# A change to a kernel

A Trainium2 kernel in Tile for eight cores. Each change is traced through the code before it is run; then its result is given, and at the end why.

## The inputs

From the reference program:

~~~python
D_MODEL = 1024
BATCH = 1
SEQ = 256
DEPTH = 2
N_MIXERS = 2
N_MEM = 256
HEAD_DIM = 64
MIX_WIDTH = D_MODEL
MEM_HEADS = 4
MEM_WIDTH = MEM_HEADS * HEAD_DIM
TOK_WIDTH = MIX_WIDTH - MEM_WIDTH
DIFF_HEADS = TOK_WIDTH // (2 * HEAD_DIM)
DIFF_V_DIM = 2 * HEAD_DIM
DIFF_WIDTH = DIFF_HEADS * DIFF_V_DIM
QK_A = DIFF_HEADS * 2 * HEAD_DIM
WIN_Q_HEADS = TOK_WIDTH // HEAD_DIM
WIN_GROUP = 3
WIN_KV_HEADS = WIN_Q_HEADS // WIN_GROUP
WIN_Q_WIDTH = WIN_Q_HEADS * HEAD_DIM
WIN_KV_WIDTH = WIN_KV_HEADS * HEAD_DIM
WIN_WIDTH = WIN_Q_WIDTH
WINDOW = 128
BLOCK = 128
D_FF = 2816
A_IN = 2 * QK_A + DIFF_WIDTH + MEM_WIDTH
B_IN = WIN_Q_WIDTH + 2 * WIN_KV_WIDTH + MEM_WIDTH
N_A = (DEPTH + 1) // 2
N_B = DEPTH // 2
DN_ALPHA = (2 * DEPTH) ** 0.25
DN_BETA = (8 * DEPTH) ** -0.25
LN_EPS = 1e-5
NEG = -1e30
kernel_name = 'hybrid_diffattn_swa_gqa_memory_macaron_deepnorm'
~~~

The reference program's inputs, by name, type and shape, before any split over the cores:

~~~text
x: bfloat16 [1, 256, 1024]
mem: bfloat16 [1, 256, 1024]
ffn1_w13: bfloat16 [2, 1024, 5632]
ffn1_w2: bfloat16 [2, 2816, 1024]
ln1_g: bfloat16 [2, 1024]
ln1_b: bfloat16 [2, 1024]
w_mem_kv: bfloat16 [2, 1024, 512]
w_out: bfloat16 [2, 1024, 1024]
ln2_g: bfloat16 [2, 1024]
ln2_b: bfloat16 [2, 1024]
ffn2_w13: bfloat16 [2, 1024, 5632]
ffn2_w2: bfloat16 [2, 2816, 1024]
ln3_g: bfloat16 [2, 1024]
ln3_b: bfloat16 [2, 1024]
a_w_in: bfloat16 [1, 1024, 2560]
a_lambda_q1: bfloat16 [1, 64]
a_lambda_k1: bfloat16 [1, 64]
a_lambda_q2: bfloat16 [1, 64]
a_lambda_k2: bfloat16 [1, 64]
a_subln_g: bfloat16 [1, 128]
b_w_in: bfloat16 [1, 1024, 1536]
b_sink: bfloat16 [1, 12]
~~~

## The kernel

This version passes the check below.

~~~python
import math
import numpy as np
import ml_dtypes
import concourse.bass as bass
from concourse import mybir
ALU = mybir.AluOpType
AF = mybir.ActivationFunctionType
BF = mybir.dt.bfloat16
F32 = mybir.dt.float32
FR = mybir.dt.float32r
HF = mybir.dt.float16
I32 = mybir.dt.int32
PE = mybir.EngineType.PE
D = 1024
FF = 2816
FS = FF // 8
ALPHA = 4.0 ** 0.25
EPS = 1e-5
EPS_LN = EPS / (ALPHA * ALPHA)
NEG = -1e30
RS = (1.87661680, -1.25213725, 0.375520646)
G8 = [list(range(8))]
def input_shard_spec():
    ax = ("core_a", "core_b", "hbm")
    return {"ffn1_w2": (None, ax, None), "ffn2_w2": (None, ax, None), "w_out": (None, ax, None)}
def _slopes(n):
    return 2.0 ** (-8.0 * np.arange(1, n + 1) / n)
def _const_table():
    t = np.zeros((8, 128, 8), np.float32)
    sa, sb = _slopes(6), _slopes(12)
    for c in range(8):
        unit = c < 6
        t[c, :, 0] = 1.0 if unit else 0.0
        t[c, :, 1] = 0.0 if unit else 1.0
        t[c, :, 2] = -8.0 * sa[c] if unit else 0.0
        t[c, :, 3] = -8.0 * sb[2 * c] if unit else 0.0
        t[c, :, 4] = -8.0 * sb[2 * c + 1] if unit else 0.0
        t[c, :, 5] = NEG if unit else 0.0
        t[c, :, 6] = EPS if unit else 1.0
    return t
def kernel(tc, ins, outs):
    nc = tc.nc
    ve, sc, gp, sy = nc.vector, nc.scalar, nc.gpsimd, nc.sync
    last = {}
    class pe:
        @staticmethod
        def matmul(*a, **k):
            last["pe"] = nc.tensor.matmul(*a, **k)
        @staticmethod
        def transpose(*a, **k):
            last["pe"] = nc.tensor.transpose(*a, **k)
    pid = nc.partition_id()
    is_mem = (pid + 2) // 8
    ctab = nc.inline_tensor(_const_table(), name="core_table")
    ident_d = nc.inline_tensor(np.eye(128).astype(ml_dtypes.bfloat16), name="ident_tab")
    from contextlib import ExitStack
    sc.preload_act_table_set("exp_and_others")
    es = ExitStack()
    with es:
        wp = es.enter_context(tc.sbuf_pool(name="w", bufs=1))
        wk = es.enter_context(tc.sbuf_pool(name="wk", bufs=2))
        pp = es.enter_context(tc.psum_pool(name="pp", bufs=1))
        def T(shape, dt, name):
            return wp.tile(shape, dt, name=name)
        es.enter_context(tc.manual_schedule())
        def dep(ins_, key):
            tc.add_manual_dep(ins_.ins, last[key].ins.name, mybir.DependencyInfo(mybir.DependencyClass.Sync, mybir.DependencyReason.DATA), reason="pace")
        x_nat = wp.tile([128, 2, D], BF, name="x_nat", tag="nat", bufs=1)
        sy.dma_start(out=x_nat[:, 0, :], in_=ins["x"][0, 0:128, :])
        ident = T([128, 128], BF, "ident")
        sc.dma_start(out=ident[:], in_=ident_d[:, :])
        cst = T([128, 8], F32, "cst")
        rows = T([128, 128], BF, "rows")
        lamv = T([128, 4, 64], BF, "lamv")
        sinkt = T([128, 16], BF, "sinkt")
        w13 = {}
        w2 = {}
        def load_ffn(l, n, kp):
            src = ins[f"ffn{n}_w13"]
            t = wp.tile([128, 8, 768], BF, name=f"w13_{l}{n}", tag="w13", bufs=3)
            gp.memset(t[:, :, 352:384], 0.0)
            gp.memset(t[:, :, 736:768], 0.0)
            w13[l, n] = t
            u = wp.tile([128, 3, D], BF, name=f"w2_{l}{n}", tag="w2", bufs=3)
            w2[l, n] = u
            for k0 in range(0, 8, kp):
                for j in range(2):
                    s = src[l, 128 * k0:128 * (k0 + kp), bass.ds(pid * FS + j * FF, FS)]
                    yield sy.dma_start(out=t[:, k0:k0 + kp, 384 * j:384 * j + FS], in_=s.rearrange("(k p) f -> p k f", p=128))
            s = ins[f"ffn{n}_w2"]
            yield sy.dma_start(out=u[:, 0:2, :], in_=s[l, 0:256, :].rearrange("(k p) d -> p k d", p=128))
            yield sy.dma_start(out=u[0:96, 2, :], in_=s[l, 256:352, :])
        def cols(src2d, off, n, out):
            return sy.dma_start(out=out, in_=src2d[:, bass.ds(off, n)].rearrange("(k p) f -> p k f", p=128))
        ffn0_loads = load_ffn(0, 1, 2)
        for _ in range(8):
            next(ffn0_loads)
        sy.dma_start(out=x_nat[:, 1, :], in_=ins["x"][0, 128:256, :])
        for _ in ffn0_loads:
            pass
        gb_names = ["ln1_g", "ln2_g", "ln3_g", "ln1_b", "ln2_b", "ln3_b"]
        gp.memset(rows[:], 0.0)
        for i, nm in enumerate(gb_names):
            sy.dma_start(out=rows[16 * i:16 * i + 16, :], in_=ins[nm][:, :].rearrange("l (c p) -> (l c) p", p=128))
        sy.dma_start(out=rows[96:97, :], in_=ins["a_subln_g"][:, :])
        sy.dma_start(out=cst[:], in_=ctab[bass.ds(pid, 1), :, :].rearrange("o p f -> (o p) f"))
        wb, wob = {}, {}
        def load_mix(l):
            par = pid % 2
            src = ins["a_w_in" if l == 0 else "b_w_in"][0]
            q = wp.tile([128, 8, 128], BF, name=f"wq{l}", tag="wq", bufs=2)
            kv = [wp.tile([128, 8, 128], BF, name=f"w{c}{l}", tag=f"w{c}", bufs=2) for c in "kv"]
            wob[l] = wp.tile([128, D], BF, name=f"wob{l}", tag="wob", bufs=2)
            wb[l] = (q, *kv)
            offs = (pid * 128 + 768, pid * 128 + 1536) if l == 0 else ((pid // 3) * 128 + 768, (pid // 3) * 128 + 1024)
            yield cols(src, pid * 128 + is_mem * (1536 if l == 0 else 512), 128, q[:])
            with tc.If(pid < 6) as br:
                for t, o in zip(kv, offs):
                    cols(src, o, 128, t[:])
            with br.Else():
                for t, o in zip(kv, (par * 128, par * 128 + 256)):
                    cols(ins["w_mem_kv"][l], o, 128, t[:])
            yield None
            yield sy.dma_start(out=wob[l][:], in_=ins["w_out"][l, :, :])
        def conv_mix(l):
            a = [pid % 3 // 2, ((pid + pid // 6) % 3 + 1) // 2]
            q, *kv = wb[l]
            ts = [q]
            for t in kv:
                n = wp.tile([128, 8, 128], BF, name="wx", bufs=2)
                for s in range(2):
                    gp.tensor_copy(n[:, :, 64 * s:64 * s + 64], t[:, :, bass.ds(a[s] * 64, 64)])
                ts.append(n)
            wb[l] = ts
        mem_nat = T([128, 2, D], BF, "mem_nat")
        for h in range(2):
            sy.dma_start(out=mem_nat[:, h, :], in_=ins["mem"][0, 128 * h:128 * h + 128, :])
        for i, nm in enumerate(["a_lambda_q1", "a_lambda_k1", "a_lambda_q2", "a_lambda_k2"]):
            sy.dma_start(out=lamv[:, i, :], in_=ins[nm][0:1, :].broadcast_to([128, 64]))
        gp.memset(sinkt[:], NEG)
        sy.dma_start(out=sinkt[:, 0:12], in_=ins["b_sink"][0:1, :].broadcast_to([128, 12]))
        def later():
            yield from load_mix(0)
            yield from load_ffn(0, 2, 4)
            yield from load_ffn(1, 1, 4)
            yield from load_mix(1)
            yield from load_ffn(1, 2, 4)
        later_it = later()
        def bulk(n):
            for _ in range(n):
                d = next(later_it, 0)
                if d not in (0, None) and "pe" in last:
                    dep(d, "pe")
        identh = T([128, 128], HF, "identh")
        onef = T([128, 128], F32, "onef")
        ones = T([128, 128], FR, "ones")
        ones128 = T([128, 128], FR, "ones128")
        dist = T([128, 2, 256], F32, "dist")
        biasA = T([128, 2, 256], F32, "biasA")
        biasB = [T([128, 2, 256], F32, f"biasB{s}") for s in range(2)]
        def consts1():
            gp.memset(onef[:], 1.0)
            gp.tensor_copy(identh[:], ident[:])
            ve.tensor_scalar(ones[:], onef[:], 1.0 / 1024.0, None, ALU.mult)
            ve.tensor_scalar(ones128[:], onef[:], 1.0 / 128.0, None, ALU.mult)
            gp.iota(dist[:], pattern=[[128, 2], [-1, 256]], base=0, channel_multiplier=1, allow_small_or_imprecise_dtypes=True)
            ve.scalar_tensor_tensor(dist[:], dist[:], -1.0, dist[:], ALU.mult, ALU.max)
            for l in range(2):
                for b in range(2):
                    gp.memset(vm[l, b][:], 0.0)
                    gp.tensor_copy(v01[l, b][:], vm[l, b][:])
        def consts2():
            ve.tensor_scalar(biasA[:], dist[:], cst[:, 2:3], None, ALU.mult)
        def consts3():
            maskw = wk.tile([128, 2, 256], F32, name="maskw", tag="Sb", bufs=2)
            ve.tensor_scalar(maskw[:], dist[:], 128.5, cst[:, 5:6], ALU.is_gt, ALU.mult)
            for s in range(2):
                ve.scalar_tensor_tensor(biasB[s][:], dist[:], cst[:, 3 + s:4 + s], maskw[:], ALU.mult, ALU.add)
        def PS(shape, dt, tag, bufs):
            return pp.tile(shape, dt, name=tag, tag=tag, bufs=bufs)
        xT0 = [T([128, 8, 128], BF, f"xT{h}") for h in range(2)]
        xor_cur = [T([128, 16, 8], BF, f"xo_i{h}") for h in range(2)]
        wz = T([128, 512], BF, "wz")
        ve.memset(wz[:], 0.0)
        def fill(n):
            ps = PS([128, 512], F32, "m", 1)
            for _ in range(n):
                nc.tensor.matmul(ps[:], wz[:, 0:128], wz[:], start=True, stop=True)
        def x_T(h):
            ps = PS([128, 8, 128], BF, "y", 2)
            for k in range(8):
                pe.transpose(ps[:, k, :], x_nat[:, h, 128 * k:128 * k + 128], ident[:])
            (ve.tensor_copy if h == 0 else sc.copy)(xT0[h][:], ps[:])
            ve.tensor_copy(xor_cur[h][:].rearrange("p t m -> p m t"), xT0[h][:, :, bass.ds(pid * 16, 16)])
            yield
        gb = T([128, 97], F32, "gb")
        def prep_gb():
            gbps = PS([128, 97], BF, "m", 1)
            pe.transpose(gbps[:], rows[0:97, :], ident[0:97, 0:97])
            ve.tensor_copy(gb[:], gbps[:])
        def g_of(n, l):
            return gb[:, (n - 1) * 16 + l * 8:(n - 1) * 16 + l * 8 + 8]
        def b_of(n, l):
            return gb[:, 48 + (n - 1) * 16 + l * 8:48 + (n - 1) * 16 + l * 8 + 8]
        gA = T([128, 1], F32, "gA")
        nls = T([128, 1], F32, "nls")
        nsink = T([128, 2], F32, "nsink")
        psink = T([128, 2], F32, "psink")
        memT = T([128, 8, 256], BF, "memT")
        def prep_small():
            lam_init = 0.8 - 0.6 * math.exp(0.0)
            ve.tensor_scalar(gA[:], gb[:, 96:97], 1.0 - lam_init, None, ALU.mult)
            ve.tensor_scalar(gA[:], gA[:], cst[:, 0:1], cst[:, 1:2], ALU.mult, ALU.add)
            lp = T([128, 2, 64], F32, "lp")
            lsum = T([128, 2], F32, "lsum")
            lamt = T([128, 1], F32, "lamt")
            for i in range(2):
                ve.tensor_tensor(lp[:, i, :], lamv[:, 2 * i, :], lamv[:, 2 * i + 1, :], ALU.mult)
            ve.tensor_reduce(lsum[:], lp[:], mybir.AxisListType.X, ALU.add)
            lex = T([128, 2], F32, "lex")
            sc.activation(lex[:], lsum[:], AF.Exp)
            ve.tensor_tensor(lamt[:], lex[:, 1:2], lex[:, 0:1], ALU.subtract)
            ve.tensor_scalar(lamt[:], lamt[:], lam_init, None, ALU.subtract)
            ve.tensor_tensor(nls[:], lamt[:], cst[:, 0:1], ALU.mult)
            ve.tensor_copy(psink[:], sinkt[:, bass.ds(pid * 2, 2)])
            ve.tensor_scalar(nsink[:], psink[:], -1.0, None, ALU.mult)
        def prep_mem():
            for h in range(2):
                ps = PS([128, 8, 128], BF, "m", 1)
                for k in range(8):
                    pe.transpose(ps[:, k, :], mem_nat[:, h, 128 * k:128 * k + 128], ident[:])
                sc.copy(memT[:, :, 128 * h:128 * h + 128], ps[:])
                yield
        km, vm, v01 = {}, {}, {}
        for l in range(2):
            for b in range(2):
                vm[l, b] = T([128, 2, 128], F32, f"vm{l}{b}")
                v01[l, b] = T([128, 2, 128], FR, f"v01_{l}{b}")
        def mem_kv(l):
            ps = PS([128, 256], F32, "gu", 3)
            for k in range(8):
                pe.matmul(ps[:], wb[l][1][:, k, :], memT[:, k, :], start=k == 0, stop=k == 7)
            km[l] = T([128, 256], F32, f"km{l}")
            sc.activation(km[l][:], ps[:], AF.Copy, scale=cst[:, 1:2])
            for b in range(2):
                ps = PS([128, 128], F32, "gu", 3)
                for k in range(8):
                    pe.matmul(ps[:], memT[:, k, 128 * b:128 * b + 128], wb[l][2][:, k, :], start=k == 0, stop=k == 7)
                t = vm[l, b]
                ve.tensor_scalar(t[:, 0, 0:64], ps[:, 0:64], cst[:, 1:2], None, ALU.mult)
                ve.tensor_scalar(t[:, 1, 64:128], ps[:, 64:128], cst[:, 1:2], None, ALU.mult)
        NST = 6
        rz, xg = {}, {}
        for i in range(3):
            for h in range(2):
                rz[i, h] = rz[i + 3, h] = T([128, 8, 16, 8], BF, f"rz{i}{h}")
                xg[i, h] = xg[i + 3, h] = T([128, 8, 16, 8], HF, f"xg{i}{h}")
        ofin = [T([16, D], BF, f"ofin{h}") for h in range(2)]
        og = [T([128, D], BF, f"og{h}") for h in range(2)]
        shared = [t[:] for t in (*[rz[i, h] for i in range(3) for h in range(2)], *[xg[i, h] for i in range(3) for h in range(2)], *og)]
        cc = es.enter_context(tc.collective(replica_groups=G8, shared_outs=shared, sems=24))
        sem_next = iter(range(24))
        def a2a(dst, src):
            s = cc.sems[next(sem_next)]
            inc = cc.remote_dma_broadcast_einops(dst[:].rearrange("p r t m -> p r (t m)"), src[:].rearrange("p r t m -> p r (t m)"), remote_sem=s, rearrange="R p S f -> S p R f")
            cc.wait_inc(s, inc, acquire=[dst[:]])
        def ag(dst, src):
            s = cc.sems[next(sem_next)]
            inc = cc.remote_dma_broadcast_einops(dst[:].rearrange("p r t m -> p r (t m)"), src[:].rearrange("p t m -> p (t m)"), remote_sem=s, repeat="R p f -> S p R f")
            cc.wait_inc(s, inc, acquire=[dst[:]])
        def xmov(i):
            if i < 0:
                return lambda h, k: xT0[h][:, k, :]
            return lambda h, k: xg[i, h][:].rearrange("p r t m -> p (r t) m")[:, :, k]
        def evac_y(i, h, ps2, scale):
            stg = wk.tile([128, 8, 16, 8], BF, name="stg")
            for j in range(2):
                dst = stg[:].rearrange("p r t m -> p m (r t)")[:, 4 * j:4 * j + 4, :]
                if j == 1:
                    sc.activation(dst, ps2[j][:], AF.Copy, scale=scale)
                else:
                    ve.tensor_scalar(dst, ps2[j][:], scale, None, ALU.mult)
            a2a(rz[i, h], stg)
        def ffn(i, l, n, h, kouter=False):
            mov = xmov(i - 1)
            W, U = w13[l, n], w2[l, n]
            hT = wk.tile([128, 3, 128], BF, name="hT")
            gus = [PS([128, 2, 128], F32, "gu", 3) for f in range(3)]
            def elem(f):
                e = wk.tile([128, 128], F32, name="e", bufs=4)
                sc.activation(e[:], gus[f][:, 0, :], AF.Tanh, scale=0.5)
                ve.scalar_tensor_tensor(e[:], e[:], 1.0, gus[f][:, 0, :], ALU.add, ALU.mult)
                ve.tensor_tensor(hT[:, f, :], e[:], gus[f][:, 1, :], ALU.mult)
            if kouter:
                for k in range(8):
                    for f in range(3):
                        for j in range(2):
                            pe.matmul(gus[f][:, j, :], W[:, k, 384 * j + 128 * f:384 * j + 128 * f + 128], mov(h, k), start=k == 0 and j == 0, stop=k == 7 and j == 1)
                for f in range(3):
                    elem(f)
                    yield
            else:
                for f in range(3):
                    for j in range(2):
                        for k in range(8):
                            pe.matmul(gus[f][:, j, :], W[:, k, 384 * j + 128 * f:384 * j + 128 * f + 128], mov(h, k), start=k == 0, stop=k == 7)
                    elem(f)
                    yield
            ys = [PS([128, 4, 128], F32, "y", 2) for _ in range(2)]
            for f in range(3):
                r = 128 if f < 2 else 96
                for m in range(8):
                    pe.matmul(ys[m // 4][:, m % 4, :], U[0:r, f, 128 * m:128 * m + 128], hT[0:r, f, :], start=f == 0 and m % 4 == 0, stop=f == 2 and m % 4 == 3)
                if f == 1:
                    yield
            evac_y(i, h, ys, 0.25 / ALPHA)
            yield
        def ln(i, l, n, h):
            z = PS([128, 128], F32, "z", 2)
            for s in range(8):
                pe.matmul(z[:], ident[:], rz[i, h][:, s, :, :].rearrange("p t m -> p (t m)"), start=s == 0, stop=False)
            pe.matmul(z[:], ident[:], xor_cur[h][:].rearrange("p t m -> p (t m)"), start=False, stop=True)
            zz = wk.tile([128, 2, 16, 8], FR, name="zz")
            z3 = z[:].rearrange("p (t m) -> p t m", m=8)
            sc.activation(zz[:, 1], z3, AF.Square)
            sc.copy(zz[:, 0], z3)
            yield
            st = PS([128, 2, 16, 8], F32, "z", 2)
            pe.matmul(st[:].rearrange("p a t m -> p (a t m)"), ones[:], zz[:].rearrange("p a t m -> p (a t m)"), start=True, stop=True)
            mv = wk.tile([128, 2, 16], F32, name="mv")
            ve.tensor_reduce(mv[:], st[:], mybir.AxisListType.X, ALU.add)
            mean = mv[:, 0, :]
            rstd = wk.tile([128, 16], F32, name="rstd")
            y2 = wk.tile([128, 16], F32, name="y2")
            var = wk.tile([128, 16], F32, name="var")
            c = wk.tile([128, 16, 8], F32, name="cz")
            p2 = wk.tile([128, 16], F32, name="p2")
            bc = lambda t: t.unsqueeze(2).broadcast_to([128, 16, 8])
            ve.tensor_tensor(y2[:], mean, mean, ALU.mult)
            ve.tensor_tensor(c[:], z3, bc(mean), ALU.subtract)
            ve.scalar_tensor_tensor(var[:], mv[:, 1, :], EPS_LN, y2[:], ALU.add, ALU.subtract)
            ve.tensor_tensor(c[:], c[:], g_of(n, l).unsqueeze(1).broadcast_to([128, 16, 8]), ALU.mult)
            ve.tensor_scalar(rstd[:].bitcast(I32), var[:].bitcast(I32), -0.5, float(0x5F3759DF), ALU.mult, ALU.add)
            ve.tensor_tensor(y2[:], rstd[:], rstd[:], ALU.mult)
            ve.tensor_tensor(c[:], c[:], bc(rstd[:]), ALU.mult)
            ve.tensor_tensor(y2[:], y2[:], var[:], ALU.mult)
            ve.tensor_scalar(p2[:], y2[:], RS[2], RS[1], ALU.mult, ALU.add)
            ve.tensor_tensor(p2[:], p2[:], y2[:], ALU.mult)
            ve.scalar_tensor_tensor(c[:], bc(p2[:]), RS[0], c[:], ALU.add, ALU.mult)
            bb = b_of(n, l).unsqueeze(1).broadcast_to([128, 16, 8])
            xb = T([128, 16, 8], HF, f"xb{i}{h}")
            ve.tensor_tensor(xb[:], c[:], bb, ALU.add)
            if i < NST - 1:
                ag(xg[i, h], xb)
            xor_cur[h] = xb
            yield
        qT = {l: T([128, 256], FR, f"qT{l}") for l in range(2)}
        kT = {l: T([128, 256], FR, f"kT{l}") for l in range(2)}
        def proj(i, l, h):
            mov = xmov(i - 1)
            hs = slice(128 * h, 128 * h + 128)
            for j, dst in ((1, kT[l]), (0, qT[l])):
                ps = PS([128, 128], F32, "gu", 3)
                for k in range(8):
                    pe.matmul(ps[:], wb[l][j][:, k, :], mov(h, k), start=k == 0, stop=k == 7)
                if j == 0:
                    sc.copy(dst[:, hs], ps[:])
                else:
                    ve.scalar_tensor_tensor(dst[:, hs], ps[:], cst[:, 0:1], km[l][:, hs], ALU.mult, ALU.add)
                yield
            ps = PS([128, 128], F32, "gu", 3)
            for k in range(8):
                pe.matmul(ps[:], mov(h, k), wb[l][2][:, k, :], start=k == 0, stop=k == 7)
            v = v01[l, h]
            if l == 0:
                ve.scalar_tensor_tensor(v[:, 0, :], ps[:], cst[:, 0:1], vm[l, h][:, 0, :], ALU.mult, ALU.add)
                ve.scalar_tensor_tensor(v[:, 1, :], ps[:], nls[:, 0:1], vm[l, h][:, 1, :], ALU.mult, ALU.add)
            else:
                for s in range(2):
                    cs = slice(64 * s, 64 * s + 64)
                    ve.scalar_tensor_tensor(v[:, s, cs], ps[:, cs], cst[:, 0:1], vm[l, h][:, s, cs], ALU.mult, ALU.add)
            yield
        def attn(i, l, h):
            hs = slice(128 * h, 128 * h + 128)
            nm = wk.tile([128, 2], F32, name="nm")
            sm = wk.tile([128, 2], F32, name="sm")
            P = wk.tile([128, 2, 256], HF, name="P")
            Sb = wk.tile([128, 2, 256], F32, name="Sb", tag="Sb", bufs=2)
            for s in range(2):
                ss = slice(64 * s, 64 * s + 64)
                S = PS([128, 256], F32, "gu", 3)
                pe.matmul(S[:], qT[l][ss, hs], kT[l][ss, :], start=True, stop=True)
                bias = biasA[:, h, :] if l == 0 else biasB[s][:, h, :]
                init = 3e38 if l == 0 else nsink[:, s:s + 1]
                ve.tensor_tensor_reduce(Sb[:, s, :], S[:], bias, -0.125, init, ALU.add, ALU.min, nm[:, s:s + 1])
                sc.activation(P[:, s, :], Sb[:, s, :], AF.Exp, bias=nm[:, s:s + 1], scale=-1.0, accum_out=sm[:, s:s + 1])
            if l == 1:
                sk = wk.tile([128, 2], F32, name="sk")
                for s in range(2):
                    sc.activation(sk[:, s:s + 1], psink[:, s:s + 1], AF.Exp, bias=nm[:, s:s + 1])
                ve.tensor_tensor(sm[:], sm[:], sk[:], ALU.add)
            rc = wk.tile([128, 2], F32, name="rc")
            ve.reciprocal(rc[:], sm[:])
            dg = wk.tile([128, 2, 128], HF, name="dg")
            for s in range(2):
                ve.tensor_scalar(dg[:, s, :], ident[:], rc[:, s:s + 1], None, ALU.mult)
            yield
            PTs = wk.tile([128, 2, 2, 128], FR, name="PTs")
            for s in range(2):
                PT = PS([128, 2, 128], F32, "gu", 3)
                for kb in range(2):
                    pe.matmul(PT[:, kb, :], P[:, s, 128 * kb:128 * kb + 128], dg[:, s, :], start=True, stop=True)
                (ve.tensor_copy if s == 0 else sc.copy)(PTs[:, s], PT[:])
            yield
            oT = PS([128, 128], F32, "z", 2)
            for s in range(2):
                for kb in range(2):
                    pe.matmul(oT[:], v01[l, kb][:, s, :], PTs[:, s, kb, :], start=s + kb == 0, stop=s + kb == 2)
            of = wk.tile([128, 128], HF, name="of")
            if l == 0:
                sq = wk.tile([128, 128], FR, name="sq")
                sc.activation(sq[:], oT[:], AF.Square)
                ms = PS([128, 128], F32, "m", 1)
                pe.matmul(ms[:], ones128[:], sq[:], start=True, stop=True)
                rr = wk.tile([128, 128], F32, name="rr")
                sc.activation(rr[:], ms[:], AF.Ln, scale=cst[:, 0:1], bias=cst[:, 6:7])
                sc.activation(rr[:], rr[:], AF.Exp, scale=-0.5)
                ve.scalar_tensor_tensor(of[:], oT[:], gA[:, 0:1], rr[:], ALU.mult, ALU.mult)
            else:
                ve.tensor_copy(of[:], oT[:])
            yield
            ys = [PS([128, 4, 128], F32, "y", 2) for _ in range(2)]
            for m in range(8):
                pe.matmul(ys[m // 4][:, m % 4, :], wob[l][:, 128 * m:128 * m + 128], of[:], start=True, stop=True)
            evac_y(i, h, ys, 1.0 / ALPHA)
            yield
        def final(h):
            ps = PS([16, 8, 128], HF, "y", 2)
            for m in range(8):
                pe.transpose(ps[:, m, :], xor_cur[h][:, :, m], identh[:])
            (ve.tensor_copy if h == 0 else sc.copy)(ofin[h][:].rearrange("p (m d) -> p m d", d=128), ps[:])
            s = cc.sems[next(sem_next)]
            inc = cc.remote_dma_broadcast_einops(og[h][:], ofin[h][:], remote_sem=s, repeat="R p f -> S (R p) f")
            cc.wait_inc(s, inc, acquire=[og[h][:]])
            sy.dma_start(out=outs[0][0, 128 * h:128 * h + 128, :], in_=og[h][:])
        def go(g, n=99, b=0):
            for _ in range(n):
                if next(g, 0) == 0:
                    break
            bulk(b)
        fill(7)
        go(x_T(0))
        fa, fb = ffn(0, 0, 1, 0, kouter=True), ffn(0, 0, 1, 1)
        go(fa, 3)
        go(x_T(1))
        consts1()
        go(fb, 2)
        go(fa)
        prep_gb()
        bulk(1)
        for l in range(2):
            i = 3 * l
            la = ln(i, l, 1, 0)
            lb = ln(i, l, 1, 1)
            if l == 0:
                pm = prep_mem()
                go(fb, 2)
                go(pm, 1)
                go(fb, 1)
                go(la, 1, 2)
                go(pm, 1)
                go(la, 1, 1)
                consts2()
                mem_kv(l)
                prep_small()
            else:
                go(fb, 3)
                go(la, 1)
                go(fb, 1)
                go(la, 1)
                go(fb, 1)
                consts3()
                mem_kv(l)
            go(lb, 1, 2)
            pa, pb = proj(i + 1, l, 0), proj(i + 1, l, 1)
            go(pa, 1, 1)
            go(lb, 1)
            go(pa, 2, 1)
            if l == 0:
                sc.preload_act_table_set("natural_log_exp_and_others")
            aa, ab = attn(i + 1, l, 0), attn(i + 1, l, 1)
            fill(4)
            go(pb, 1, 1)
            go(aa, 1)
            go(pb, 1, 1)
            go(ab, 1)
            go(pb, 1)
            fill(4)
            go(aa, 1, 1)
            fill(2)
            go(ab, 1, 1)
            go(aa, 1)
            fill(2)
            go(ab, 1, 1)
            fill(2)
            go(aa, 1)
            go(ab, 1, 1)
            fill(6)
            if l == 0:
                sc.preload_act_table_set("exp_and_others")
            la, lb = ln(i + 1, l, 2, 0), ln(i + 1, l, 2, 1)
            fa, fb = ffn(i + 2, l, 2, 0), ffn(i + 2, l, 2, 1)
            go(la, 1)
            go(la, 1, 1)
            go(lb, 1)
            go(lb, 1)
            go(fa, 3, 2)
            go(fa, 2, 1)
            la = ln(i + 2, l, 3, 0)
            go(fb, 3, 2)
            go(la, 1)
            go(fb, 1, 1)
            go(la, 1)
            if l == 0:
                conv_mix(1)
            go(fb, 1)
            lb = ln(i + 2, l, 3, 1)
            if l == 0:
                fa, fb = ffn(i + 3, 1, 1, 0), ffn(i + 3, 1, 1, 1)
                go(fa, 1)
                go(lb, 1)
                go(fa, 1)
                go(lb, 1)
                go(fa)
            else:
                final(0)
                go(lb)
                final(1)
~~~

## The check

Each version is built for the chip and then run in the instruction-level simulator with its race detector on. The run must end, and the outputs must be finite and agree with the reference within bounds. A version can fail by a data race, a semaphore race, a deadlock, NaN or inf, wrong values, a read of memory that it has not written, or a refusal by the build. The simulator fills memory that was never written with NaN and refuses most reads of bytes that still belong to an earlier tile. Tile gives a tile its slot at its first write; tiles of one tag take their slots in the order in which the code first writes them, while other ready work may be reordered; a deadlock over slots is found when the kernel is built. The race detector takes semaphore waits and drains, with what follows from them, as order. Queue order serves between TensorE's matmuls and transposes, except in the row-tile case below; on another engine it does not order a compute instruction's write after an earlier compute instruction's read, whatever the distance. It also counts as data races, when nothing orders them, two engines on one PSUM bank and 32-partition quadrant, reads included; two matmuls from different row tiles of one tiling mode into one bank and quadrant; and two Pool instructions in which different Q7 cores both read or both write the same 16 partitions, the cores being counted from each operand's start partition. A wait on an engine's compute instruction covers its earlier compute instructions. Most reads of SBUF or PSUM bytes last written under another tensor's name are refused, padding included.

## Change 1, to the kernel above

~~~diff
--- before.py
+++ after.py
@@ -98,12 +98,19 @@
         sy.dma_start(out=x_nat[:, 1, :], in_=ins["x"][0, 128:256, :])
         for _ in ffn0_loads:
             pass
-        gb_names = ["ln1_g", "ln2_g", "ln3_g", "ln1_b", "ln2_b", "ln3_b"]
         gp.memset(rows[:], 0.0)
-        for i, nm in enumerate(gb_names):
-            sy.dma_start(out=rows[16 * i:16 * i + 16, :], in_=ins[nm][:, :].rearrange("l (c p) -> (l c) p", p=128))
-        sy.dma_start(out=rows[96:97, :], in_=ins["a_subln_g"][:, :])
-        sy.dma_start(out=cst[:], in_=ctab[bass.ds(pid, 1), :, :].rearrange("o p f -> (o p) f"))
+        gp.memset(sinkt[:], NEG)
+        def load_small():
+            gb_names = ["ln1_g", "ln2_g", "ln3_g", "ln1_b", "ln2_b", "ln3_b"]
+            q = []
+            for i, nm in enumerate(gb_names):
+                q.append(gp.dma_start(out=rows[16 * i:16 * i + 16, :], in_=ins[nm][:, :].rearrange("l (c p) -> (l c) p", p=128)))
+            dep(q[0], "pe")
+            gp.dma_start(out=rows[96:97, :], in_=ins["a_subln_g"][:, :])
+            gp.dma_start(out=cst[:], in_=ctab[bass.ds(pid, 1), :, :].rearrange("o p f -> (o p) f"))
+            for i, nm in enumerate(["a_lambda_q1", "a_lambda_k1", "a_lambda_q2", "a_lambda_k2"]):
+                gp.dma_start(out=lamv[:, i, :], in_=ins[nm][0:1, :].broadcast_to([128, 64]))
+            gp.dma_start(out=sinkt[:, 0:12], in_=ins["b_sink"][0:1, :].broadcast_to([128, 12]))
         wb, wob = {}, {}
         def load_mix(l):
             par = pid % 2
@@ -135,10 +142,6 @@
         mem_nat = T([128, 2, D], BF, "mem_nat")
         for h in range(2):
             sy.dma_start(out=mem_nat[:, h, :], in_=ins["mem"][0, 128 * h:128 * h + 128, :])
-        for i, nm in enumerate(["a_lambda_q1", "a_lambda_k1", "a_lambda_q2", "a_lambda_k2"]):
-            sy.dma_start(out=lamv[:, i, :], in_=ins[nm][0:1, :].broadcast_to([128, 64]))
-        gp.memset(sinkt[:], NEG)
-        sy.dma_start(out=sinkt[:, 0:12], in_=ins["b_sink"][0:1, :].broadcast_to([128, 12]))
         def later():
             yield from load_mix(0)
             yield from load_ffn(0, 2, 4)
@@ -146,11 +149,12 @@
             yield from load_mix(1)
             yield from load_ffn(1, 2, 4)
         later_it = later()
+        next(later_it)
         def bulk(n):
             for _ in range(n):
                 d = next(later_it, 0)
-                if d not in (0, None) and "pe" in last:
-                    dep(d, "pe")
+                if d not in (0, None) and "src" in last:
+                    dep(d, "src")
         identh = T([128, 128], HF, "identh")
         onef = T([128, 128], F32, "onef")
         ones = T([128, 128], FR, "ones")
@@ -180,12 +184,12 @@
             return pp.tile(shape, dt, name=tag, tag=tag, bufs=bufs)
         xT0 = [T([128, 8, 128], BF, f"xT{h}") for h in range(2)]
         xor_cur = [T([128, 16, 8], BF, f"xo_i{h}") for h in range(2)]
-        wz = T([128, 512], BF, "wz")
+        wz = T([128, 128], BF, "wz")
         ve.memset(wz[:], 0.0)
         def fill(n):
-            ps = PS([128, 512], F32, "m", 1)
+            ps = PS([128, 128], F32, "m", 1)
             for _ in range(n):
-                nc.tensor.matmul(ps[:], wz[:, 0:128], wz[:], start=True, stop=True)
+                nc.tensor.matmul(ps[:], wz[:], wz[:], start=True, stop=True)
         def x_T(h):
             ps = PS([128, 8, 128], BF, "y", 2)
             for k in range(8):
@@ -260,14 +264,16 @@
         shared = [t[:] for t in (*[rz[i, h] for i in range(3) for h in range(2)], *[xg[i, h] for i in range(3) for h in range(2)], *og)]
         cc = es.enter_context(tc.collective(replica_groups=G8, shared_outs=shared, sems=24))
         sem_next = iter(range(24))
-        def a2a(dst, src):
+        def a2a(dst, src, n):
             s = cc.sems[next(sem_next)]
             inc = cc.remote_dma_broadcast_einops(dst[:].rearrange("p r t m -> p r (t m)"), src[:].rearrange("p r t m -> p r (t m)"), remote_sem=s, rearrange="R p S f -> S p R f")
             cc.wait_inc(s, inc, acquire=[dst[:]])
-        def ag(dst, src):
+            bulk(n)
+        def ag(dst, src, n):
             s = cc.sems[next(sem_next)]
             inc = cc.remote_dma_broadcast_einops(dst[:].rearrange("p r t m -> p r (t m)"), src[:].rearrange("p t m -> p (t m)"), remote_sem=s, repeat="R p f -> S p R f")
             cc.wait_inc(s, inc, acquire=[dst[:]])
+            bulk(n)
         def xmov(i):
             if i < 0:
                 return lambda h, k: xT0[h][:, k, :]
@@ -277,10 +283,10 @@
             for j in range(2):
                 dst = stg[:].rearrange("p r t m -> p m (r t)")[:, 4 * j:4 * j + 4, :]
                 if j == 1:
-                    sc.activation(dst, ps2[j][:], AF.Copy, scale=scale)
+                    last["src"] = sc.activation(dst, ps2[j][:], AF.Copy, scale=scale)
                 else:
                     ve.tensor_scalar(dst, ps2[j][:], scale, None, ALU.mult)
-            a2a(rz[i, h], stg)
+            a2a(rz[i, h], stg, loads_after[i, h, 0])
         def ffn(i, l, n, h, kouter=False):
             mov = xmov(i - 1)
             W, U = w13[l, n], w2[l, n]
@@ -349,9 +355,9 @@
             ve.scalar_tensor_tensor(c[:], bc(p2[:]), RS[0], c[:], ALU.add, ALU.mult)
             bb = b_of(n, l).unsqueeze(1).broadcast_to([128, 16, 8])
             xb = T([128, 16, 8], HF, f"xb{i}{h}")
-            ve.tensor_tensor(xb[:], c[:], bb, ALU.add)
+            last["src"] = ve.tensor_tensor(xb[:], c[:], bb, ALU.add)
             if i < NST - 1:
-                ag(xg[i, h], xb)
+                ag(xg[i, h], xb, loads_after[i, h, 1])
             xor_cur[h] = xb
             yield
         qT = {l: T([128, 256], FR, f"qT{l}") for l in range(2)}
@@ -386,31 +392,32 @@
             sm = wk.tile([128, 2], F32, name="sm")
             P = wk.tile([128, 2, 256], HF, name="P")
             Sb = wk.tile([128, 2, 256], F32, name="Sb", tag="Sb", bufs=2)
+            S = PS([128, 2, 256], F32, "gu", 3)
             for s in range(2):
                 ss = slice(64 * s, 64 * s + 64)
-                S = PS([128, 256], F32, "gu", 3)
-                pe.matmul(S[:], qT[l][ss, hs], kT[l][ss, :], start=True, stop=True)
+                pe.matmul(S[:, s, :], qT[l][ss, hs], kT[l][ss, :], start=True, stop=True)
+            for s in range(2):
                 bias = biasA[:, h, :] if l == 0 else biasB[s][:, h, :]
                 init = 3e38 if l == 0 else nsink[:, s:s + 1]
-                ve.tensor_tensor_reduce(Sb[:, s, :], S[:], bias, -0.125, init, ALU.add, ALU.min, nm[:, s:s + 1])
+                ve.tensor_tensor_reduce(Sb[:, s, :], S[:, s, :], bias, -0.125, init, ALU.add, ALU.min, nm[:, s:s + 1])
                 sc.activation(P[:, s, :], Sb[:, s, :], AF.Exp, bias=nm[:, s:s + 1], scale=-1.0, accum_out=sm[:, s:s + 1])
             if l == 1:
                 sk = wk.tile([128, 2], F32, name="sk")
                 for s in range(2):
                     sc.activation(sk[:, s:s + 1], psink[:, s:s + 1], AF.Exp, bias=nm[:, s:s + 1])
                 ve.tensor_tensor(sm[:], sm[:], sk[:], ALU.add)
+            yield
             rc = wk.tile([128, 2], F32, name="rc")
             ve.reciprocal(rc[:], sm[:])
             dg = wk.tile([128, 2, 128], HF, name="dg")
             for s in range(2):
                 ve.tensor_scalar(dg[:, s, :], ident[:], rc[:, s:s + 1], None, ALU.mult)
-            yield
             PTs = wk.tile([128, 2, 2, 128], FR, name="PTs")
             for s in range(2):
-                PT = PS([128, 2, 128], F32, "gu", 3)
+                PT = PS([128, 2, 128], F32, "y", 2)
                 for kb in range(2):
                     pe.matmul(PT[:, kb, :], P[:, s, 128 * kb:128 * kb + 128], dg[:, s, :], start=True, stop=True)
-                (ve.tensor_copy if s == 0 else sc.copy)(PTs[:, s], PT[:])
+                (ve.tensor_copy if s == 1 else sc.copy)(PTs[:, s], PT[:])
             yield
             oT = PS([128, 128], F32, "z", 2)
             for s in range(2):
@@ -420,6 +427,7 @@
             if l == 0:
                 sq = wk.tile([128, 128], FR, name="sq")
                 sc.activation(sq[:], oT[:], AF.Square)
+                yield
                 ms = PS([128, 128], F32, "m", 1)
                 pe.matmul(ms[:], ones128[:], sq[:], start=True, stop=True)
                 rr = wk.tile([128, 128], F32, name="rr")
@@ -428,6 +436,7 @@
                 ve.scalar_tensor_tensor(of[:], oT[:], gA[:, 0:1], rr[:], ALU.mult, ALU.mult)
             else:
                 ve.tensor_copy(of[:], oT[:])
+                yield
             yield
             ys = [PS([128, 4, 128], F32, "y", 2) for _ in range(2)]
             for m in range(8):
@@ -443,21 +452,22 @@
             inc = cc.remote_dma_broadcast_einops(og[h][:], ofin[h][:], remote_sem=s, repeat="R p f -> S (R p) f")
             cc.wait_inc(s, inc, acquire=[og[h][:]])
             sy.dma_start(out=outs[0][0, 128 * h:128 * h + 128, :], in_=og[h][:])
-        def go(g, n=99, b=0):
+        def go(g, n=99):
             for _ in range(n):
                 if next(g, 0) == 0:
                     break
-            bulk(b)
-        fill(7)
+        la_n = [[1, 1, 2, 4], [1, 2, 1, 2], [1, 1, 1, 1], [1, 1, 1, 2], [0] * 4, [0] * 4]
+        loads_after = {(i, h, x): la_n[i][2 * h + x] for i in range(6) for h in range(2) for x in range(2)}
+        fill(28)
         go(x_T(0))
         fa, fb = ffn(0, 0, 1, 0, kouter=True), ffn(0, 0, 1, 1)
         go(fa, 3)
+        load_small()
         go(x_T(1))
         consts1()
         go(fb, 2)
         go(fa)
         prep_gb()
-        bulk(1)
         for l in range(2):
             i = 3 * l
             la = ln(i, l, 1, 0)
@@ -467,13 +477,14 @@
                 go(fb, 2)
                 go(pm, 1)
                 go(fb, 1)
-                go(la, 1, 2)
+                go(la, 1)
                 go(pm, 1)
-                go(la, 1, 1)
+                go(la, 1)
                 consts2()
                 mem_kv(l)
                 prep_small()
             else:
+                conv_mix(1)
                 go(fb, 3)
                 go(la, 1)
                 go(fb, 1)
@@ -481,48 +492,45 @@
                 go(fb, 1)
                 consts3()
                 mem_kv(l)
-            go(lb, 1, 2)
+            go(lb, 1)
             pa, pb = proj(i + 1, l, 0), proj(i + 1, l, 1)
-            go(pa, 1, 1)
+            go(pa, 1)
             go(lb, 1)
-            go(pa, 2, 1)
+            go(pa, 2)
             if l == 0:
                 sc.preload_act_table_set("natural_log_exp_and_others")
             aa, ab = attn(i + 1, l, 0), attn(i + 1, l, 1)
+            fill(10)
+            go(pb, 2)
+            go(aa, 1)
+            go(pb, 1)
+            go(ab, 1)
+            fill(16)
+            go(aa, 1)
+            fill(8)
+            go(ab, 1)
+            go(aa, 1)
+            go(ab, 1)
+            go(aa, 1)
+            go(ab, 1)
+            go(aa, 1)
             fill(4)
-            go(pb, 1, 1)
-            go(aa, 1)
-            go(pb, 1, 1)
             go(ab, 1)
-            go(pb, 1)
-            fill(4)
-            go(aa, 1, 1)
-            fill(2)
-            go(ab, 1, 1)
-            go(aa, 1)
-            fill(2)
-            go(ab, 1, 1)
-            fill(2)
-            go(aa, 1)
-            go(ab, 1, 1)
-            fill(6)
+            fill(12)
             if l == 0:
                 sc.preload_act_table_set("exp_and_others")
             la, lb = ln(i + 1, l, 2, 0), ln(i + 1, l, 2, 1)
             fa, fb = ffn(i + 2, l, 2, 0), ffn(i + 2, l, 2, 1)
             go(la, 1)
-            go(la, 1, 1)
+            go(la, 1)
             go(lb, 1)
             go(lb, 1)
-            go(fa, 3, 2)
-            go(fa, 2, 1)
+            go(fa, 5)
             la = ln(i + 2, l, 3, 0)
-            go(fb, 3, 2)
+            go(fb, 3)
             go(la, 1)
-            go(fb, 1, 1)
+            go(fb, 1)
             go(la, 1)
-            if l == 0:
-                conv_mix(1)
             go(fb, 1)
             lb = ln(i + 2, l, 3, 1)
             if l == 0:
~~~

### Trace

1. The hunks in order.
 - Small loads (`rows`, `cst`, `lamv`, `sinkt`) move from the `sy` queue to `gp`, inside `load_small`, with a `dep` on `last["pe"]`; the `sinkt` memset moves up.
 - `next(later_it)` runs early; `bulk` now paces on `last["src"]`.
 - `wz` and the `fill` tile shrink to 128 columns (tag "m").
 - `a2a` and `ag` take a count and call `bulk(n)`, read from `loads_after`; `last["src"]` is set in `evac_y` and `ln`.
 - `attn`: one `S` of `[128, 2, 256]` F32 (tag "gu") replaces two; `yield`s move; `PT` goes to tag "y"; the copy engines swap.
 - `go` loses `b`; the schedule is reordered; `conv_mix(1)` moves to the start of l = 1.

2. Small loads: who writes before the first read? `load_small()` runs after `go(fa, 3)`, so `last["pe"]` exists. `prep_gb()` reads `rows[0:97, :]` later. Rows 0..95 come from six 16-row DMAs, row 96 from `a_subln_g`, all over the earlier memset. The first reader of `cst` is `consts2` or `mem_kv`, later in the code than its DMA. `lamv` and `sinkt` are read in `prep_small`, later still. `sinkt` gets its memset before its DMA, and Tile tracks that write-after-write. GpSimd may issue plain DMAs, with no cast here. Closed.

3. Does the count of bulk loads fit the uses? `load_mix` yields 3; `load_ffn` with kp = 4 yields 2·2 + 2 = 6. The total is 3 + 6 + 6 + 3 + 6 = 24, of which one is taken early. `la_n` sums to 8 + 6 + 4 + 5 = 23, so the rest is consumed exactly.
 - Items 1–2 finish mix 0, 3–8 ffn(0,2), 9–14 ffn(1,1), 15–17 mix 1, 18–23 ffn(1,2).
 - The first `a2a` (0,0) issues item 1, the `If` with k and v, before `mem_kv(0)`. Item 2, `wob[0]`, comes with ln (0,0), before attention.
 - After i = 0, 8 items are out, so `w13[0,2]` exists for ffn(2). After i = 1, 14 are out, so `w13[1,1]` exists for ffn(3). After i = 2, 18 are out, so `wb[1]` exists for `conv_mix(1)`.
 - i = 3 issues the last 5, before ffn(5) uses `w13[1,2]`.
 The keys cover i in 0..5, and `ln` at i = 5 issues no `ag`. No missing key and no unwritten weight.

4. Do the slots of tags w13 and w2 (bufs=3) lock up? The fourth tile of each is first written at items 18 onward and waits for the release of (0,1), whose readers belong to ffn(0), long issued. The item's `dep` points to a source already created. Nothing circular shows.

5. `last["src"]` before use: `evac_y` assigns it in the j = 1 pass before calling `a2a`, which calls `bulk`. `ln` assigns it before `ag`. The name is defined whenever `bulk` runs. Closed.

6. `fill`: `wz[:]` is 128×128, written by `ve.memset`. The PSUM tile is 512 bytes per partition in its own "m" bank, and nothing reads it. Stationary and moving operands are the same tile, both only read. Closed.

7. Generator steps in `attn`. For l = 0 the yields stand after S, after PTs, after `sq`, after `of`, and after `evac_y`: 5. For l = 1, `else` yields once and the common `yield` follows: also 5. The schedule calls `go(aa, 1)` five times and `go(ab, 1)` five times, so each reaches its `a2a`.
 Tag "z" has two slots: aa's oT and ab's oT, both live across the new yield, with no `ln` tile begun between. Tag "y" has two: aa's PTs are copied out, then ab's, then the `ys`. Banks total gu 3 + y 2 + m 1 + z 2 = 8, as before. No lock appears.

8. `PT` in tag "y": each s has its own tile, two full 128-row matmuls to disjoint columns, then one copy. `start=True` on kb = 1 clears only bits; the kb = 0 data stays, and nothing accumulates onto it. Closed.

9. The `S` tile. The new lines are `S = PS([128, 2, 256], F32, "gu", 3)` and `pe.matmul(S[:, s, :], qT[l][ss, hs], kT[l][ss, :], start=True, stop=True)`. Size per partition: 2 · 256 · 4 = 2048 bytes, exactly one bank.
 - Trip s = 0: `ss` = 0..63, so K = 64 from partition 0, a row tile at row 0, writing bytes 0..1023 of all 128 partitions, all four quadrants.
 - Trip s = 1: `ss` = 64..127, a row tile at row 64, writing bytes 1024..2047 of the same bank and the same quadrants.
 The two matmuls now follow each other with no other instruction between them. Previously each trip allocated its own `S`, and two live tiles never share a bank.

10. Could clearing bits be the only effect? The second `start=True` clears bits over the whole bank, yet neither product accumulates, so the sums would survive that alone.

11. Is anything ordering the two writes in step 9? The columns are disjoint, and both run on TensorE, where only queue order stands between them. The Trainium skill's PSUM page says different row tiles may not access one PSUM bank at the same time and that software must synchronise them; it reports the collision error measured for two such writes into one bank × quadrant. Its TensorE page says matmuls on different row groups run concurrently, a few nanoseconds apart. No semaphore, drain or `dep` separates the pair: `dep` is applied to loads only. The readers (`tensor_tensor_reduce`) come after both matmuls. The check names this pair a data race explicitly, so it stands on every schedule.

12. Other PSUM sharing by engines: `S[:, 0, :]` and `S[:, 1, :]` are both read by VectorE after both matmuls, so nothing from TensorE needs to run beside those reads. `sc.activation` reads `Sb` in SBUF. No further bank conflict here.

13. Weighing: loads, counts, slots and step counts close. The fault of step 9 occurs at every `attn` call, first for l = 0, h = 0, and does not depend on timing luck in the detector's rules. No build refusal or lock is seen ahead of it. The forecast is a data race between the two score matmuls, from row tiles 0 and 64, in one "gu" bank.

Verdict before the run: it fails with a data race (chance of passing: 4 in 100).

### Result

The version failed with a data race.

~~~text
concourse.bass_interp.WorkerRaceCondition: Worker process crashed during simulation: 1 (exit code 1), 2 (exit code 1), 3 (exit code 1), 4 (exit code 1), 5 (exit code 1), 6 (exit code 1), 7 (exit code 1), 8 (exit code 1)
Worker 1 raised bass_rust.PsumBankConflict: PSUM bank conflict (core 0): PE WRITE(gu_694) and the earlier PE WRITE(gu_694) both use PSUM bank 4, partitions 0-31, and nothing orders them: the earlier instruction is PE instruction #597 and engine PE is only synchronized with PE instructions through #580. PSUM collision: two Tensor Engine matmuls from different row tiles (stationary operands at SBUF partitions 0 and 64, tiling mode 64x128) write the same PSUM bank quadrant (partitions 0-127 and 0-127) without ordering. The PE array runs different row tiles of one tiling mode concurrently; on trn2 [cut]
Prior Instruction I-695 :  PE Matmult wait:S[DVE_88]>=67 out=[dt.float32@gu_694_set:[[512, 128], [1, 256]]] in=[dt.float32r@kT0_195_set:[[256, 64], [1, 256]], dt.float32r@qT0_193_set:[[256, 64], [1, 128]]] start_tensor_calc=True stop_tensor_calc=True tile_size=(64, 128) tile_position=(0, 0)  layer=timed_kernel
Current Instruction I-696 :  PE Matmult out=[dt.float32@gu_694_set+256:[[512, 128], [1, 256]]] in=[dt.float32r@kT0_195_set+16384:[[256, 64], [1, 256]], dt.float32r@qT0_193_set+16384:[[256, 64], [1, 128]]] start_tensor_calc=True stop_tensor_calc=True tile_size=(64, 128) tile_position=(64, 0)  update:S[PE_88]+=2 layer=timed_kernel
Prior Instruction Traceback:
File "kernel.py", line 505, in kernel
go(aa, 1)
File "kernel.py", line 457, in go
if next(g, 0) == 0:
File "kernel.py", line 398, in attn
pe.matmul(S[:, s, :], qT[l][ss, hs], kT[l][ss, :], start=True, stop=True)
File "kernel.py", line 48, in m
~~~

## Trying a fix

Steps 9 and 11 found this fault. The message's I-695 and I-696 are the `S[:, 0, :]` and `S[:, 1, :]` matmuls, stationary operands at partitions 0 and 64, both writing `gu_694` in bank 4 for `go(aa, 1)`. The repair gives each row tile its own "gu" bank.

~~~diff
--- before.py
+++ after.py
@@ -393,12 +393,12 @@
             P = wk.tile([128, 2, 256], HF, name="P")
             Sb = wk.tile([128, 2, 256], F32, name="Sb", tag="Sb", bufs=2)
-            S = PS([128, 2, 256], F32, "gu", 3)
+            S = [PS([128, 256], F32, "gu", 3) for _ in range(2)]
             for s in range(2):
                 ss = slice(64 * s, 64 * s + 64)
-                pe.matmul(S[:, s, :], qT[l][ss, hs], kT[l][ss, :], start=True, stop=True)
+                pe.matmul(S[s][:], qT[l][ss, hs], kT[l][ss, :], start=True, stop=True)
             for s in range(2):
                 bias = biasA[:, h, :] if l == 0 else biasB[s][:, h, :]
                 init = 3e38 if l == 0 else nsink[:, s:s + 1]
-                ve.tensor_tensor_reduce(Sb[:, s, :], S[:, s, :], bias, -0.125, init, ALU.add, ALU.min, nm[:, s:s + 1])
+                ve.tensor_tensor_reduce(Sb[:, s, :], S[s][:], bias, -0.125, init, ALU.add, ALU.min, nm[:, s:s + 1])
                 sc.activation(P[:, s, :], Sb[:, s, :], AF.Exp, bias=nm[:, s:s + 1], scale=-1.0, accum_out=sm[:, s:s + 1])
             if l == 1:
~~~

Two live tiles never share a bank, so the 64-row matmuls no longer meet. Each call holds two of three "gu" slots; projection tiles and the other half's scores wait only for readers already issued, so no slot lock appears. PSUM stays at eight banks. The remaining risk is a fault after the first attention call that the early stop hid, in the moved yields, the small loads on Pool or the load pacing; none shows in the code. Chance of passing: 86 in 100.

The patched version passed the check.

The run confirms that separate banks end the race between the score matmuls, and no second fault showed; the patched version was not run on a chip. The patch cures the fault and writes no explicit wait, though with two "gu" tiles a call a later "gu" tile may have to wait for a slot that it did not need before. It gives up only the single `S` tile, so each call takes two "gu" slots, while both matmuls still precede the reduces. No other place needs mending. The other hunks passed together, and none is proven alone.

## Why change 1 failed

The rule comes from the Trainium skill's PSUM page: two TensorE matmuls from different row tiles of one tiling mode may not be in one PSUM bank and quadrant unordered. Before the change the operands were the same, but each trip made its own `S = PS([128, 256], F32, "gu", 3)`. A chip would be harmed: the skill measured error 1004 for such pairs at 4 or more fp32 columns, and here there are 256.

The trace in hindsight. The forecast was right. Steps 9 and 11 decided it.

Step 3 is false where it says "Item 2, `wob[0]`, comes with ln (0,0)": in the l = 0 branch `go(fb, 1)` reaches the (0,1) `a2a`, whose count is 2, before `la` reaches its `ag`, so that `a2a` issues items 2 and 3. The closing still holds, since this is earlier than attention. Its totals recount right: 24 items, one taken early, 23 left.

Step 7 says that both `oT` tiles are live across the new yield. That holds only for l = 0: for l = 1, `ve.tensor_copy(of[:], oT[:])` stands before the new yield, and nothing reads `oT` after it. The closing on tag "z" still holds, since this needs the slots for less of the code.

The pass of the patched version supports the closings on loads, on tags "y", "m" and "z" and on yield counts, as those lines are unchanged in it. For "gu" it shows that two `S` tiles a call do not lock with three slots.

To carry over. When two matmuls from different row tiles of one tiling mode (here stationary operands at partitions 0 and 64) are moved into one PSUM tile, check whether they write the same bank and 32-partition quadrant with only queue order between them, since disjoint columns and TensorE queue order do not separate different row tiles.
